# A change to a kernel

A Trainium2 kernel in raw Bass. Each change is traced through the code before it is run; then its result is given, and at the end why.

## The inputs

From the reference program:

~~~python
D_MODEL = 1024
BATCH = 1
SEQ = 256
DEPTH = 2
GRID_W = 64
CTX_LEN = 256
RWKV_HEADS = 8
RWKV_HEAD_DIM = 64
RWKV_WIDTH = RWKV_HEADS * RWKV_HEAD_DIM
DECAY_LORA = 64
AAA_LORA = 64
GATE_LORA = 128
N_DIR = 2
GN_EPS = 64e-5
MLA_HEADS = 8
QK_NOPE = 64
QK_ROPE = 32
QK_HEAD = QK_NOPE + QK_ROPE
V_HEAD = 64
MLA_WIDTH = MLA_HEADS * V_HEAD
Q_LORA = 384
KV_LORA = 128
ROPE_AXIS = QK_ROPE // 2
ROPE_THETA = 10000.0
Q_BLOCK = 128
FNO_GROUPS = 8
FNO_GROUP_DIM = 64
FNO_WIDTH = FNO_GROUPS * FNO_GROUP_DIM
N_BRANCH = 3
N_RWKV_IN = 3 * RWKV_WIDTH + N_DIR * DECAY_LORA + N_DIR * AAA_LORA + GATE_LORA
N_MLA_IN = Q_LORA + KV_LORA + QK_ROPE
N_IN = N_RWKV_IN + N_MLA_IN + FNO_WIDTH + N_BRANCH * D_MODEL
IN_SPLITS = (N_RWKV_IN, N_RWKV_IN + N_MLA_IN, N_RWKV_IN + N_MLA_IN + FNO_WIDTH)
FFN_HIDDEN = ((8 * D_MODEL + 3 * 256 - 1) // (3 * 256)) * 256
RMS_EPS = 1e-6
kernel_name = "hybrid_rwkv7_mla_fnet_dit_block"
~~~

The reference program's inputs, by name, type and shape:

~~~text
x: float32 [1, 256, 1024]
c: float32 [1, 1024]
ctx: float32 [1, 256, 1024]
c_ctx: float32 [1024]
w_mod: float32 [2, 1024, 6144]
b_mod: float32 [2, 6144]
g_norm1: float32 [2, 1024]
w_in: float32 [2, 1024, 6048]
mu_prev: float32 [2, 1920]
mu_next: float32 [2, 1920]
w0: float32 [2, 2, 512]
w2: float32 [2, 2, 64, 512]
a0: float32 [2, 2, 512]
a2: float32 [2, 2, 64, 512]
k_k: float32 [2, 512]
k_a: float32 [2, 512]
r_k: float32 [2, 8, 64]
g2: float32 [2, 128, 512]
gn_w: float32 [2, 512]
gn_b: float32 [2, 512]
w_rwkv_o: float32 [2, 512, 1024]
g_cq: float32 [2, 384]
g_ckv: float32 [2, 128]
w_uq: float32 [2, 384, 768]
w_ukv: float32 [2, 128, 1024]
g_qn: float32 [2, 96]
g_kn: float32 [2, 96]
w_mla_o: float32 [2, 512, 1024]
w_fno: float32 [2, 512, 1024]
w_out: float32 [2, 1024, 1024]
g_norm2: float32 [2, 1024]
w_ffn_in: float32 [2, 1024, 5632]
w_ffn_out: float32 [2, 2816, 1024]
~~~

## The kernel

This version passes the check below. Parts that the changes do not touch are left out, as marked.

~~~python
from contextlib import ExitStack
import concourse.bass as bass
import numpy as np
from concourse import mybir
FP32 = mybir.dt.float32
FP32R = mybir.dt.float32r
ACT = mybir.ActivationFunctionType
ALU = mybir.AluOpType
AX = mybir.AxisListType
P = 128
D = 1024
DT = D // P
SEQ = 256
CTX = 256
TOK = CTX + SEQ
DEPTH = 2
GRID_W = 64
HEADS = 8
HD = 64
PAIRS = HEADS // 2
WIDTH = HEADS * HD
NDIR = 2
Z_R, Z_K, Z_V, Z_W, Z_A, Z_G = 0, 4, 8, 12, 13, 14
Z_TILES = 15
N_RWKV_IN = Z_TILES * P
QK_NOPE, QK_ROPE = 64, 32
QK = QK_NOPE + QK_ROPE
VH = 64
# ... lines 29 to 43 left out
SLOTS = 3
SLOT = 2048
CHUNKS = 3
CHUNK_W = SLOT // 2
# ... lines 48 to 82 left out
        for part in (0, h):
# ... lines 84 to 115 left out
    def mark(self, ins):
        self.made += Signal.trips
        return ins.then_inc(self.sem, 1)
# ... lines 119 to 134 left out
def build_in(ctx, nc, ins, out):
    def sb(name, shape):
        return ctx.enter_context(nc.sbuf_tensor(name, shape, FP32))
    def sig(name):
        return Signal(ctx, nc, name)
# ... lines 140 to 159 left out
    w2_sb = sb("w2_sb", [P, WIDTH])
    a2_sb = sb("a2_sb", [P, WIDTH])
    g2_sb = sb("g2_sb", [P, WIDTH])
    DEC = [sb(f"decay_{d}", [P, PAIRS]) for d in range(NDIR)]
    BANK = ctx.enter_context(nc.psum_tensor("BANK", [P, 8, 512], FP32))
# ... lines 165 to 171 left out
    WORK0 = SLOTS * SLOT
    RING = place("RING", 0, SLOTS * SLOT).rearrange("p (s n) -> p s n", s=SLOTS)
    H0 = arena_n - 2 * DT * TOK
    W0 = H0 - 2 * CHUNKS * CHUNK_W
    WORK_N = arena_n - WORK0
    WORK = place("WORK", WORK0, WORK_N)
    HS = parts("H", H0, DT)
    WS2 = parts("W", W0, CHUNKS, CHUNK_W)
    def carve(mem, at, *shape):
        n = 1
        for s in shape:
            n *= s
        flat = mem[:, at:at + n]
        if len(shape) == 1:
            return flat
        names = "abcd"[:len(shape)]
        return flat.rearrange(f"p ({' '.join(names)}) -> p {' '.join(names)}",
                              **{k: s for k, s in zip(names[1:], shape[1:])})
# ... lines 190 to 195 left out
    class Loads:
        def __init__(self, sources):
            self.sources = sources
            self.first = ring["next"]
            self.sent = 0
            ring["next"] += len(sources)
        def start(self, sp, n):
            for i in range(self.sent, n):
                sp.dma_start(self.view(i), self.sources[i]).then_inc(slot_full[(self.first + i) % SLOTS], 16)
            self.sent = n
        def issue(self, sp, used=None, ahead=None):
            count = len(self.sources)
            self.start(sp, min(SLOTS, count))
            for i in range(SLOTS, count):
                if used(i - SLOTS):
                    sp.wait_ge(*used(i - SLOTS))
                self.start(sp, i + 1)
            if ahead:
                for i in range(min(SLOTS, len(ahead.sources))):
                    if count + i >= SLOTS and used(count + i - SLOTS):
                        sp.wait_ge(*used(count + i - SLOTS))
                    ahead.start(sp, i + 1)
        def view(self, i):
            src = self.sources[i]
            k, w = src.shape[1], src.shape[2]
            s = (self.first + i) % SLOTS
            return RING[:, s, 0:k * w].rearrange("p (k w) -> p k w", k=k)
        def arrived(self, pe, i):
            n = self.first + i
            pe.wait_ge(slot_full[n % SLOTS], 16 * (n // SLOTS + 1))
            return self.view(i)
    class Chunks:
        def __init__(self, sources, chunks, used):
            self.loads = Loads(sources)
            self.sources = sources
            self.chunks = chunks
            self.used = used
            self.early = 0
        def start(self, sp, n):
            self.loads.start(sp, n)
        def issue(self, sp, ahead=None):
            last = {load: c for c, (load, *_) in enumerate(self.chunks)}
            self.loads.issue(sp, lambda i: low_ready(last[i] + 1 - self.early) if last[i] >= self.early else None, ahead)
        def raw(self, c):
            load, k0, k, c0, w = self.chunks[c]
            return self.loads.view(load)[:, k0:k0 + k, c0:c0 + w]
        def part(self, x, c):
            _, _, k, _, w = self.chunks[c]
            return WS2[x][:, c % CHUNKS, 0:k * w].rearrange("p (k w) -> p k w", k=k)
        def make_high(self, act, c):
            self.loads.arrived(act, self.chunks[c][0])
            high_ready.mark(nc.scalar.activation(self.part(0, c), self.raw(c), ACT.Copy))
        def make_low(self, c):
            low_ready.mark(nc.vector.tensor_tensor(self.part(1, c), self.raw(c), self.part(0, c).bitcast(FP32), ALU.subtract))
        def high(self, act, c):
            if self.early <= c < len(self.chunks):
                if c >= CHUNKS:
                    act.wait_ge(*self.used(c - CHUNKS))
                self.make_high(act, c)
        def low(self, dve, c):
            if self.early <= c < len(self.chunks):
                dve.wait_ge(*high_ready(c + 1 - self.early))
                self.make_low(c)
        def arrived(self, pe, c):
            if c >= self.early:
                pe.wait_ge(*low_ready(c + 1 - self.early))
            return self.part(0, c), self.part(1, c)
        def high_ahead(self, act, before=None):
            for c in range(CHUNKS):
                if before:
                    n = len(before.chunks)
                    act.wait_ge(*before.used(max(q for q in range(n) if q % CHUNKS == c)))
                self.make_high(act, c)
        def low_ahead(self, dve, before=None):
            done = len(before.chunks) - before.early if before else 0
            for c in range(CHUNKS):
                dve.wait_ge(*high_ready(done + c + 1))
                self.make_low(c)
            return CHUNKS
    def product3(out, w, x, start, stop):
        nc.tensor.matmul(out, w[0], x[0], start=start, stop=False)
        nc.tensor.matmul(out, w[0], x[1], start=False, stop=False)
        return nc.tensor.matmul(out, w[1], x[0], start=False, stop=stop)
# ... lines 279 to 291 left out
    h_ready = sig("h_ready")
    product = sig("product")
    evacuated = sig("evacuated")
    first_cut = sig("first_cut")
# ... lines 296 to 301 stand in the diff
    dft_in = ctx.enter_context(nc.semaphore("dft_in"))
    H_DRAM = [nc.dram_tensor(f"h_{x}", [P, DT * TOK], FP32, kind="Internal").ap() for x in ("high", "low")]
    def stage():
# ... lines 305 to 318 left out
    class Modulation:
        def __init__(self, l, supers, banks, turned_bank):
            self.l, self.supers, self.banks, self.turned_bank = l, supers, banks, turned_bank
            self.loads = [(g, k) for g in supers for k in range(DT)]
            self.first = mod_sent["n"]
            mod_sent["n"] += len(self.loads)
        def load(self, sp, i):
# ... lines 326 to 328 left out
            s = (self.first + i) % MOD_SLOTS
            src = ins["w_mod"][self.l][k * P:(k + 1) * P, g * MOD_COLS:(g + 1) * MOD_COLS]
            sp.dma_start(MOD_W[:, s], src).then_inc(mod_full[s], 16)
        def multiply(self, pe, i):
            g, k = self.loads[i]
            n = self.first + i
# ... lines 335 to 352 left out
        def take(self, act, a):
            act.wait_ge(*mod_used(DT * (a + 1)))
            mod_summed.mark(nc.scalar.activation(MOD_ROWS[:, self.supers[a]], BANK[:, self.banks[a]], ACT.Copy))
    def pad_condition(pool):
        padded.mark(nc.gpsimd.memset(silu_wide, 0.0))
    def widen_condition(act):
        act.wait_ge(*padded(1))
        wide_ready.mark(nc.scalar.activation(silu_wide[:, :, 0:2], silu_c[:], ACT.Copy))
    def finish_modulation(dve, session):
        steps = 0
        for a, g in enumerate(session.supers):
# ... lines 364 to 367 left out
            if g != 1:
# ... lines 369 to 372 left out
                steps += 1
                dve.wait_ge(*mod_step(steps))
# ... lines 375 to 406 left out
    tokens = carve(WORK, 0, 4, D)
    c_rows = carve(WORK, 4 * D, P)[0:2 * DT]
# ... lines 409 to 412 left out
    def opening(session, ahead):
        with stage() as block:
            @block.sync
            def _(sp):
# ... lines 417 to 425 left out
                ahead.loads.start(sp, SLOTS)
# ... lines 427 to 472 left out
    def norm(scale, shift, t0, ahead, banks, save=False):
# ... lines 474 to 478 left out
        with stage() as block:
# ... lines 480 to 491 left out
            def _(pe):
# ... lines 493 to 497 left out
                pe.wait_ge(*low_ready(AHEAD_TILES))
                for k in range(DT):
                    i = len(segs) * (k + 1)
                    pe.wait_ge(*gate_ready(i))
                    pe.wait_ge(*h_ready(i - i // 3))
# ... lines 503 to 507 left out
            def _(dve):
# ... lines 509 to 516 left out
                for i in range(len(cells) + LAG):
# ... lines 518 to 522 left out
                    if i >= LAG and i - LAG in lows:
                        k, s = cells[i - LAG]
                        a, b = s * CTX, (s + 1) * CTX
                        dve.wait_ge(*gate_ready(i - LAG + 1))
# ... lines 527 to 529 left out
            def _(pool):
                for i, (k, s) in enumerate(cells):
                    if i % 3 == 2:
                        a, b = s * CTX, (s + 1) * CTX
                        pool.wait_ge(*gate_ready(i + 1))
# ... lines 535 to 538 left out
            def _(sp):
                if save:
                    sp.wait_ge(*h_ready(len(cells) - len(cells) // 3))
# ... lines 542 to 544 left out
        ahead.early = CHUNKS
# ... lines 546 to 590 left out
    F0 = Z_TILES * TOK
    KK = carve(WORK, F0, PAIRS, TOK)
    KD = [carve(WORK, F0 + (1 + d) * WIDTH * 4, PAIRS, TOK) for d in range(NDIR)]
# ... lines 594 to 596 left out
    WORK_USED = F0 + 9 * WIDTH * 4
# ... lines 598 to 600 left out
    def features(session):
# ... lines 602 to 608 left out
        with stage() as block:
# ... lines 610 to 626 left out
            def _(act):
# ... lines 628 to 649 left out
                for j in range(PAIRS):
                    for d in range(NDIR):
                        act.wait_ge(*gate_ready(NDIR * PAIRS + NDIR * j + d + 1))
# ... lines 653 to 656 left out
            def _(pe):
                def gates(n):
# ... lines 659 to 662 left out
                    if n >= 2:
                        pe.wait_ge(*gate_ready(2 * n - 2))
# ... lines 665 to 695 left out
                for j in range(PAIRS):
                    pe.wait_ge(*gate_ready(4 * PAIRS - 4 + j + 1))
# ... lines 698 to 704 left out
            def _(dve):
                def scan_gates(d, j):
                    dve.wait_ge(*gate_ready(NDIR * j + d + 1))
# ... lines 708 to 720 left out
                for j in range(PAIRS):
                    dve.wait_ge(*dve_sig(j + 2))
                    for d in range(NDIR):
                        dve.wait_ge(*h_ready(NDIR * j + d + 1))
# ... lines 725 to 809 left out
    def scan(context_y):
# ... lines 811 to 826 left out
        with stage() as block:
# ... lines 828 to 906 left out
            def _(dve):
# ... lines 908 to 926 left out
                def step(i, need_y, more):
# ... lines 928 to 946 left out
                    for l in range(1, LEVELS):
                        for d in range(NDIR):
# ... lines 949 to 953 left out
                            else:
                                for h in range(2):
                                    rows, cols = of_head(h, first_half(d)), later_half(d)
                                    last = nc.vector.tensor_tensor(T2[d][rows, 1, :, cols], T2[d][rows, 1, :, cols],
                                                                   pairs(4 * d + B_LT, HALF)[rows, :, cols], ALU.subtract)
# ... lines 959 to 987 left out
            def _(pe):
                def each(bank, at, width, lhs, rhs, stride=None):
                    stride = stride or width
                    for j in range(PAIRS):
                        for rows in (UP, DOWN):
                            last = nc.tensor.matmul(BANK[rows, bank, at + j * stride:at + j * stride + width],
                                                    lhs(j)[rows], rhs(j)[rows], start=True, stop=True)
# ... lines 995 to 998 left out
                def side_by_side(width, *products):
                    last = [None] * len(products)
                    for j in range(PAIRS):
                        for x, (bank, at, (rows, to), lhs, rhs, start, stop) in enumerate(products):
                            for h in range(2):
                                last[x] = nc.tensor.matmul(BANK[to[h], bank, at + j * width:at + (j + 1) * width], lhs(j)[rows[h]], rhs(j)[rows[h]],
# ... lines 1005 to 1013 left out
                def step(i, need_y, more):
# ... lines 1015 to 1082 left out
                    w_own = lambda d, first: (4 * d + B_L, 0, CROSS, lambda j: QR_KEPT[d][:, j, 0], lambda j: STATE[d][:, j], first, not first)
                    w_other = lambda d, first: (4 * d + B_L, 0, STAY_OTHER, lambda j: GRAM_X[d][:, j, 0], lambda j: V_X[d][:, j], first, not first)
                    y_own = lambda d, first: (4 * d + B_G, 0, STAY, lambda j: STATE[d][:, j], lambda j: QR_KEPT[d][:, j, 1], first, False)
                    y_other = lambda d, first: (4 * d + B_G, 0, BACK, lambda j: V_X[d][:, j], lambda j: GRAM_X[d][:, j, 1], first, False)
# ... lines 1087 to 1110 left out
                run(pe, step)
        Signal.end_stage()
    TILES = PAIRS * TOK
    OR0 = WORK0 + F0 + 3 * TILES + TOK * 2
# ... lines 1115 to 1125 stand in the diff
                ahead.start(sp, SLOTS)
                for x in range(2):
                    sp.dma_start(HS[x].bitcast(FP32).rearrange("p k t -> p (k t)"), H_DRAM[x]).then_inc(h_back, 16)
                sp.wait_ge(h_back, 32 * (l + 1))
            @block.tensor
            def _(pe):
                for j in range(PAIRS):
                    sums.mark(nc.tensor.matmul(BANK[:, j, 0:n], head_ones[:], Y[:, j, t0:], start=True, stop=True))
                for j in range(PAIRS):
                    pe.wait_ge(*scaled(j + 1))
                    product.mark(nc.tensor.matmul(BANK[:, 4 + j, 0:n], head_ones[:], A1[:, j, t0:], start=True, stop=True))
                for j in range(PAIRS):
# ... lines 1138 to 1140 left out
                    last = nc.tensor.matmul(BANK[0:HEADS, 0, 0:n], pick_heads[:, j], A2[:, j, t0:], start=(j == 0), stop=(j == PAIRS - 1))
# ... lines 1142 to 1146 left out
                for j in range(PAIRS):
                    h_ready.mark(nc.tensor.matmul(BANK[:, j, 0:n], spread_heads[:, j], head_rows[:, 0:n], start=True, stop=True))
            @block.scalar
            def _(act):
# ... lines 1151 to 1161 stand in the diff
                for j in range(PAIRS):
                    dve_sig.mark(nc.vector.tensor_tensor(A1[:, j, t0:], KD[0][:, j, t0:], KD[1][:, j, t0:], ALU.add))
                    dve.wait_ge(*dve_sig(3 * j + 1))
                    dve_sig.mark(nc.vector.tensor_scalar(A1[:, j, t0:], A1[:, j, t0:], v("r_k", j), None, ALU.mult))
                    dve.wait_ge(*dve_sig(3 * j + 2))
                    scaled.mark(nc.vector.tensor_tensor(A1[:, j, t0:], A1[:, j, t0:], Z[:, Z_R + j, t0:], ALU.mult))
                    dve.wait_ge(*sums(j + 1))
                    dve_sig.mark(nc.vector.scalar_tensor_tensor(Y[:, j, t0:], BANK[:, j, 0:n], -1.0 / HD, Y[:, j, t0:], ALU.mult, ALU.add))
                c = 3 * PAIRS
# ... lines 1171 to 1176 stand in the diff
                dve.wait_ge(*dve_sig(c))
                merged.mark(nc.vector.reciprocal(head_rows[:, 0:n], head_rows[:, 0:n]))
                for j in range(PAIRS):
                    dve.wait_ge(*h_ready(j + 1))
# ... lines 1181 to 1183 left out
                    c += 1
                    dve_sig.mark(nc.vector.scalar_tensor_tensor(Y[:, j, t0:], Y[:, j, t0:], v("gn_b", j), A3[:, j, t0:], ALU.add, ALU.add))
                    dve.wait_ge(*dve_sig(c))
# ... lines 1187 to 1194 stand in the diff
    KHD = carve(WORK, (5 + HEADS) * TOK, HEADS, TOK)
    VT = carve(WORK, (5 + 2 * HEADS) * TOK, 4, WIDTH)
    OM1 = (9 + 2 * HEADS) * TOK
    O_M = [place("o_mla_high", WORK0, TILES, FP32R).rearrange("p (k t) -> p k t", t=TOK),
           place("o_mla_low", WORK0 + OM1, TILES, FP32R).rearrange("p (k t) -> p k t", t=TOK)]
    assert WORK0 + OM1 + TILES <= OR0, (OM1, OR0)
    M1 = OR0 - WORK0 + 2 * TILES
    MT = carve(WORK, M1, 4, TOK)
    assert WORK0 + M1 + 5 * TOK <= W0, (M1, W0)
# ... lines 1204 to 1212 left out
    def mla_project(l, w, ahead):
        groups = (((3,), KV_LORA, "g_ckv"), ((2, 0, 1), Q_LORA, "g_cq"))
        sq = carve(WORK, 5 * TOK, 6, TOK)
        with stage() as block:
            @block.sync
            def _(sp):
                w.issue(sp, ahead)
            @block.tensor
            def _(pe):
                def sum_group(g, first):
                    tiles = groups[g][0]
                    for i, m in enumerate(tiles):
                        pe.wait_ge(*squares(first + i + 1))
                        last = nc.tensor.matmul(BANK[:, 5 + g], ones[:], sq[:, m], start=(i == 0), stop=(i == len(tiles) - 1))
                    sums.mark(last)
                for c, m in enumerate(MLA_ORDER):
                    wm = w.arrived(pe, c)
                    rows = P if m < 4 else QK_ROPE
                    for k in range(DT):
                        last = product3(BANK[0:rows, m], [x[:, k] for x in wm], [x[:, k] for x in HS], k == 0, k == DT - 1)
# ... lines 1233 to 1238 left out
            def _(act):
# ... lines 1240 to 1242 left out
                for c in range(CHUNKS):
                    w.high(act, c)
                for c, m in enumerate(MLA_ORDER):
                    rows = P if m < 4 else QK_ROPE
# ... lines 1247 to 1249 left out
                    evacuated.mark(nc.scalar.activation(ZM[0:rows, m], BANK[0:rows, m], ACT.Copy))
                    w.high(act, c + CHUNKS)
# ... lines 1252 to 1274 left out
    Q_SCALE = carve(WORK, M1 + 4 * TOK + 256, 2, HEADS, 4)
    def mla_heads(l, tq, loads):
        U = 2 * HEADS
# ... lines 1278 to 1284 left out
        inverse = carve(WORK, M1 + 4 * TOK, 2, 4, HEADS)
        means = carve(WORK, M1 + 4 * TOK + 320, TOK)[0:HEADS]
        q_tiles = slice(tq // P, 4)
        assert WORK0 + M1 + 5 * TOK + 320 <= W0
        V_BANKS = (1, 2, 4, 5)
        with stage() as block:
            @block.tensor
            def _(pe):
# ... lines 1293 to 1326 left out
                for h in range(HEADS + 1):
# ... lines 1328 to 1331 left out
                    if h >= 1:
# ... lines 1333 to 1341 left out
                        if h >= 3:
                            pe.wait_ge(*gate_ready(h - 1))
                        elif h == 1:
                            pe.wait_ge(*gate_ready(1))
# ... lines 1346 to 1351 left out
                pe.wait_ge(*gate_ready(HEADS + 1))
                turn_sums(1)
                for t, bank in enumerate(V_BANKS):
                    pe.wait_ge(*(evacuated(U - 2 + t) if t < 2 else key_scaled(HEADS - 3 + t)))
# ... lines 1356 to 1358 left out
            def _(act):
                act.wait_ge(*first_cut(1))
                act_sig.mark(nc.scalar.activation(k_rope, KHD[ROPE, 0], ACT.Copy, scale=g_head[ROPE, 1:2]))
                for x in range(2):
                    act_sig.mark(nc.scalar.activation(sq(x)[ROPE], KHD[ROPE, 0], ACT.Square))
                for u in range(U):
                    h = u % HEADS
                    t = tq if is_q(u) else 0
                    rows = slice(0, QK if is_q(u) else QK_NOPE)
# ... lines 1368 to 1370 left out
                    squares.mark(nc.scalar.activation(sq(u)[rows, t:], BANK[rows, u % 3, t:], ACT.Square))
                    out, g = (QH, 0) if is_q(u) else (KHD, 1)
                    evacuated.mark(nc.scalar.activation(out[rows, h, t:], BANK[rows, u % 3, t:], ACT.Copy, scale=g_head[rows, g:g + 1]))
# ... lines 1374 to 1378 left out
                for t, bank in enumerate(V_BANKS):
                    act.wait_ge(*rows_turned(t + 1))
                    slot_used.mark(nc.scalar.activation(VT[:, t], BANK[:, bank], ACT.Copy))
            @block.vector
            def _(dve):
# ... lines 1384 to 1386 left out
                gate_ready.mark(nc.vector.tensor_tensor(turned(0)[ROPE], BANK[ROPE, 6, 0:SEQ], sin[ROPE], ALU.mult))
# ... lines 1388 to 1393 left out
                for h in range(HEADS):
# ... lines 1395 to 1400 left out
                    elif h == 0:
                        dve.wait_ge(*h_ready(2))
                    gate_ready.mark(nc.vector.tensor_tensor(turned(h), BANK[0:QK, 6 + h % 2, 0:SEQ], sin, ALU.mult))
                dve.wait_ge(*sums(U))
# ... lines 1405 to 1412 left out
            def _(pool):
                pool.wait_ge(*act_sig(3))
                pool.wait_ge(*gate_ready(1))
                h_ready.mark(nc.gpsimd.tensor_tensor(k_rope[:, CTX:], k_rope[:, CTX:], cos[ROPE], ALU.mult))
                pool.wait_ge(*h_ready(1))
                h_ready.mark(nc.gpsimd.tensor_tensor(k_rope[:, CTX:], k_rope[:, CTX:], turned(0)[ROPE], ALU.add))
                pool.wait_ge(*h_ready(2))
# ... lines 1420 to 1422 left out
                for h in range(HEADS):
                    x = QH[0:QK, h, CTX:]
                    pool.wait_ge(*gate_ready(h + 2))
# ... lines 1426 to 1429 left out
    def attention(tq, ahead):
        units = [(h, q) for h in range(HEADS) for q in range(tq // P, TOK // P)]
        U = len(units)
        keys = lambda u: TOK if units[u][1] * P >= CTX else CTX
        PR = lambda u: MT[:, u % 2]
# ... lines 1435 to 1440 stand in the diff
                ahead.start(sp, len(ahead.sources))
            @block.tensor
            def _(pe):
                for u in range(-2, U + 2):
                    if u + 2 < U:
# ... lines 1446 to 1450 left out
                    if u >= 2:
                        h, q = units[u - 2]
                        rows = slice((h % 2) * VH, (h % 2 + 1) * VH)
# ... lines 1454 to 1457 left out
                        for k in range(n):
                            last = nc.tensor.matmul(BANK[rows, 4 + u % 2, 0:P], VT[:, k, h * VH:(h + 1) * VH], PTR(u - 2)[:, k * P:(k + 1) * P],
                                                    start=(k == 0), stop=(k == n - 1))
                        sums.mark(last)
                    if 1 <= u <= U:
# ... lines 1463 to 1469 left out
            def _(dve):
                c = 0
                for u in range(-1, U + 2):
                    if 1 <= u <= U:
                        dve.wait_ge(*squares(u))
                        c += 1
# ... lines 1476 to 1481 stand in the diff
                        dve_sig.mark(nc.vector.reduce_max(stat[:, 0, u + 1:u + 2], BANK[:, SCORES[(u + 1) % 4], 0:keys(u + 1)], AX.X))
                        dve.wait_ge(*dve_sig(c))
                        h, q = units[u + 1]
                        gate_ready.mark(nc.vector.tensor_tensor(stat[:, 1, u + 1:u + 2], stat[:, 0, u + 1:u + 2], Q_SCALE[:, 1, h, q:q + 1], ALU.mult))
                    if u >= 2:
                        h, q = units[u - 2]
# ... lines 1488 to 1495 stand in the diff
                for u in range(U + 1):
                    if u < U:
                        act.wait_ge(*gate_ready(u + 1))
                        if u >= 2:
                            act.wait_ge(*rows_turned(u - 1))
# ... lines 1501 to 1511 stand in the diff
    OF0 = 4 * TILES
    O_F = parts("o_fourier", WORK0 + OF0, PAIRS)
    assert OF0 + 2 * TILES <= OM1
    dft_feature = carve(WORK, M1, 2 * P)
    dft_token = carve(WORK, M1 + 2 * P, 2, 2 * SEQ)
# ... lines 1517 to 1520 left out
    def fourier(l, t0, w, ahead):
        n = TOK - t0
        tiles = list(range(t0 // P, 4))
        with stage() as block:
            @block.sync
            def _(sp):
                sp.dma_start(dft_feature, ins["dft_feature"]).then_inc(dft_in, 16)
                sp.dma_start(dft_token, ins["dft_token"].rearrange("(t p) n -> p t n", p=P)).then_inc(dft_in, 16)
                w.issue(sp, ahead)
            @block.tensor
            def _(pe):
                for m in range(PAIRS):
                    wm = w.arrived(pe, m)
                    for k in range(DT):
                        last = product3(BANK[:, m, 0:n], [x[:, k] for x in wm], [x[:, k, t0:] for x in HS], k == 0, k == DT - 1)
# ... lines 1536 to 1546 left out
                for m in range(PAIRS):
                    for s in range(t0 // CTX, 2):
# ... lines 1549 to 1551 left out
                        for part in range(2):
                            for t in range(2):
                                last = nc.tensor.matmul(BANK[:, i % 4, 0:SEQ], UF[:, m, 2 * s + t, part * P:(part + 1) * P],
                                                        dft_token[:, t, part * SEQ:(part + 1) * SEQ],
                                                        start=(part == 0 and t == 0), stop=(part == 1 and t == 1))
# ... lines 1557 to 1559 left out
            def _(act):
                for c in range(PAIRS):
                    w.high(act, c)
                for m in range(PAIRS):
                    act.wait_ge(*product(m + 1))
                    evacuated.mark(nc.scalar.activation(ZF[:, m, t0:], BANK[:, m, 0:n], ACT.Copy))
                i = 0
                for m in range(PAIRS):
                    for t in tiles:
# ... lines 1569 to 1579 stand in the diff
                        dve.wait_ge(*sums(i + 1))
                        o = [x[:, m, s * SEQ:(s + 1) * SEQ] for x in O_F]
                        dve_sig.mark(nc.vector.tensor_copy(o[0], BANK[:, i % 4, 0:SEQ]))
# ... lines 1583 to 1589 stand in the diff
             place("merge_low", WORK0 + M1, DT * TOK, FP32R).rearrange("p (k t) -> p k t", t=TOK)]
    TMP = place("merge_tiles", WORK0 + 3 * TILES, 4 * TOK).rearrange("p (k t) -> p k t", t=TOK)
    assert WORK0 + M1 + DT * TOK <= W0, (WORK0 + M1 + DT * TOK, W0)
    steps = [(mm, b) for mm in range(DT // 2) for b in range(3)]
    def merge_weights(l):
        wi = ins["w_in"][l]
        sources, chunks = [], []
        for i, (mm, b) in enumerate(steps):
            c = C_GATE + b * D + mm * 2 * P
            wo = ins[("w_rwkv_o", "w_mla_o", "w_fno")[b]][l]
# ... lines 1600 to 1611 stand in the diff
                w.issue(sp, ahead)
            @block.tensor
            def _(pe):
                for i, (mm, b) in enumerate(steps):
                    for m in range(2):
                        u = 2 * i + m
                        wg = w.arrived(pe, 3 * i + m)
                        if i > 0:
                            pe.wait_ge(*gate_ready(u - 1))
                        for k in range(DT):
                            last = product3(BANK[:, m, 0:n], [x[:, k] for x in wg], [x[:, k, t0:] for x in HS], k == 0, k == DT - 1)
                        pe_sig.mark(last)
                    wo = w.arrived(pe, 3 * i + 2)
                    for m in range(2):
                        u = 2 * i + m
                        if i > 0:
                            pe.wait_ge(*scaled(u - 1))
                        for k in range(PAIRS):
# ... lines 1630 to 1635 stand in the diff
                    w.high(act, c)
                for i, (mm, b) in enumerate(steps):
                    for m in range(2):
                        u = 2 * i + m
                        act.wait_ge(*pe_sig(u + 1))
                        w.high(act, 3 * (i + 1) + m)
                        if u >= 2:
                            act.wait_ge(*scaled(u - 1))
# ... lines 1644 to 1655 stand in the diff
                    w.low(dve, c)
# ... lines 1657 to 1662 stand in the diff
                        dve.wait_ge(*product(u + 1))
                        if b == 0:
                            if mm > 0:
                                dve.wait_ge(*h_ready(2 * (mm - 1) + m + 1))
# ... lines 1667 to 1669 left out
                    if b == 2:
                        for m in range(2):
                            dve.wait_ge(*merged(2 * mm + m + 1))
# ... lines 1673 to 1679 stand in the diff
                    for m in range(2):
                        u = 2 * i + m
                        if b > 0:
# ... lines 1683 to 1686 left out
        ahead.early = CHUNKS
# ... lines 1688 to 1697 left out
    def project_out(l, t0, w, ahead):
        n = TOK - t0
        with stage() as block:
            @block.sync
            def _(sp):
                w.issue(sp, ahead)
            @block.tensor
# ... lines 1705 to 1711 stand in the diff
            def _(act):
                for c in range(DT):
                    w.high(act, c)
            @block.vector
            def _(dve):
                for c in range(CHUNKS):
                    w.low(dve, c)
                for m in range(DT):
                    dve.wait_ge(*product(m + 1))
                    add_to_stream(dve, m, m, 2, t0, evacuated.mark)
                    w.low(dve, m + CHUNKS)
        Signal.end_stage()
    HID = parts("hidden", WORK0, FT)
    FTMP = place("ffn_tiles", WORK0 + 2 * FT * TOK, 2 * TOK).rearrange("p (k t) -> p k t", t=TOK)
    assert WORK0 + 2 * FT * TOK + 2 * TOK <= W0, (W0,)
# ... lines 1727 to 1733 left out
    def ffn_in(l, t0, w, ahead):
        n = TOK - t0
        tile = lambda u: FTMP[:, u % 2, 0:n]
        with stage() as block:
            @block.sync
            def _(sp):
                w.issue(sp, ahead)
            @block.tensor
            def _(pe):
                for c in range(AHEAD_TILES):
                    (product if c % 2 else pe_sig).count(pe)
                for u in range(FT):
                    for g in range(2):
# ... lines 1747 to 1749 left out
                        if u >= 2:
                            pe.wait_ge(*(gate_ready if g == 0 else scaled)(u - 1))
                        for k in range(DT):
                            last = product3(BANK[:, 2 * g + u % 2, 0:n], [x[:, k] for x in wm], [x[:, k, t0:] for x in HS], k == 0, k == DT - 1)
                        (pe_sig if g == 0 else product).mark(last)
            @block.scalar
            def _(act):
                for c in range(CHUNKS):
                    w.high(act, c)
                for u in range(FT):
                    act.wait_ge(*pe_sig(u + 1))
                    w.high(act, 2 * u + CHUNKS)
                    if u >= 2:
                        act.wait_ge(*evacuated(u - 1))
                    gate_ready.mark(nc.scalar.activation(tile(u), BANK[:, u % 2, 0:n], ACT.Silu))
                    w.high(act, 2 * u + 1 + CHUNKS)
                    act.wait_ge(*scaled(u + 1))
                    merged.mark(nc.scalar.activation(HID[0][:, u, t0:], tile(u), ACT.Copy))
                ahead.high_ahead(act, w)
            @block.vector
            def _(dve):
                for c in range(CHUNKS):
                    w.low(dve, c)
                for u in range(FT):
                    w.low(dve, 2 * u + CHUNKS)
                    dve.wait_ge(*gate_ready(u + 1))
                    dve.wait_ge(*product(u + 1))
                    scaled.mark(nc.vector.tensor_tensor(tile(u), tile(u), BANK[:, 2 + u % 2, 0:n], ALU.mult))
                    w.low(dve, 2 * u + 1 + CHUNKS)
                    dve.wait_ge(*merged(u + 1))
                    evacuated.mark(nc.vector.tensor_tensor(HID[1][:, u, t0:], tile(u), HID[0][:, u, t0:].bitcast(FP32), ALU.subtract))
                ahead.low_ahead(dve, w)
        ahead.early = CHUNKS
        Signal.end_stage()
    HALF_CHUNKS = FT // 2
    def ffn_out_weights(l):
        wo = ins["w_ffn_out"][l].rearrange("(k p) n -> p k n", p=P)
        sources, chunks = [], []
        for x in range(2):
            for k in range(0, FT, 4):
                chunks += [(len(sources), kk, 2, 0, D // 2) for kk in range(0, min(4, FT - k), 2)]
                sources.append(wo[:, k:min(k + 4, FT), x * (D // 2):(x + 1) * (D // 2)])
        def used(c):
            x, at = divmod(c, HALF_CHUNKS)
            return product(4 * (x + 1)) if at == HALF_CHUNKS - 1 else slot_used(c + 1 - x)
        return Chunks(sources, chunks, used)
    def ffn_out(l, t0, w, session, ahead):
# ... lines 1797 to 1803 left out
        with stage() as block:
            @block.sync
            def _(sp):
                if not session:
                    w.issue(sp)
                else:
# ... lines 1810 to 1813 left out
                    last = {load: c for c, (load, *_) in enumerate(w.chunks)}
                    for x in range(SLOTS, len(w.sources)):
                        if last[x - SLOTS] >= w.early:
                            sp.wait_ge(*low_ready(last[x - SLOTS] + 1 - w.early))
# ... lines 1818 to 1824 left out
                    for x in range(SLOTS):
                        sp.wait_ge(*low_ready(last[len(w.sources) - SLOTS + x] + 1 - w.early))
                        ahead.loads.start(sp, x + 1)
            @block.tensor
            def _(pe):
                for c in range(2 * HALF_CHUNKS):
# ... lines 1831 to 1836 left out
                    for kk in range(2):
                        k = 2 * at + kk
                        for m in range(4):
                            last = product3(BANK[:, 4 * x + m, 0:n], [y[:, kk, m * P:(m + 1) * P] for y in wk], [y[:, k, t0:] for y in HID],
# ... lines 1841 to 1856 left out
            def _(act):
                if session:
                    widen_condition(act)
                for c in range(2 * HALF_CHUNKS):
                    w.high(act, c)
                    if session and c == HALF_CHUNKS // 2 + CHUNKS:
                        session.take(act, 0)
                    if session and c == HALF_CHUNKS + CHUNKS - 2:
# ... lines 1865 to 1868 left out
            def _(dve):
                for c in range(2 * HALF_CHUNKS):
                    w.low(dve, c)
                    if session and c == 3 + CHUNKS:
# ... lines 1873 to 1890 left out
        t0 = CTX if l == DEPTH - 1 else 0
# ... lines 1892 to 1945 left out
~~~

## The check

Each version is built for the chip and then run in the instruction-level simulator with its race detector on. The run must end, and the outputs must be finite and agree with the reference within bounds. A version can fail by a data race, a semaphore race, a deadlock, NaN or inf, wrong values, a read of memory that it has not written, or a refusal by the build. The simulator fills memory that was never written with NaN and refuses most reads of bytes that still belong to an earlier tile.

## Change 1, to the kernel above

~~~diff
--- before.py
+++ after.py
@@ -296,6 +296,7 @@
     gate_ready = sig("gate_ready")
     merged = sig("merged")
     high_ready = sig("weights_high")
+    o_high = sig("branch_output_high")
     low_ready = sig("weights_low")
     h_saved = ctx.enter_context(nc.semaphore("h_saved"))
     h_back = ctx.enter_context(nc.semaphore("h_back"))
@@ -1115,11 +1116,12 @@
     O_R = parts("o_rwkv", OR0, PAIRS)
     def rwkv_output(l, t0, ahead):
         n = TOK - t0
-        A1 = carve(WORK, F0 + 6 * WIDTH * 4, PAIRS, TOK)
-        A2 = carve(WORK, F0 + 7 * WIDTH * 4, PAIRS, TOK)
+        A1 = carve(WORK, F0 + 23 * TOK, PAIRS, TOK)
+        A2 = carve(WORK, F0 + 27 * TOK, PAIRS, TOK)
+        assert WORK0 + F0 + 31 * TOK <= W0
         head_rows = carve(WORK, F0 + 5 * WIDTH * 4 + 2 * TOK, TOK)[0:HEADS]
-        A3 = carve(WORK, F0 + 8 * WIDTH * 4, PAIRS, TOK)
-        A4 = carve(WORK, WORK_USED, PAIRS, TOK)
+        A3 = KK
+        A4 = KD[0]
         with stage() as block:
             @block.sync
             def _(sp):
@@ -1151,11 +1153,12 @@
                 for j in range(PAIRS):
                     act.wait_ge(*dve_sig(3 * j + 3))
                     squares.mark(nc.scalar.activation(A2[:, j, t0:], Y[:, j, t0:], ACT.Square))
+                ahead.high_ahead(act)
                 act.wait_ge(*merged(1))
                 inverse_rms.mark(nc.scalar.activation(head_rows[:, 0:n], head_rows[:, 0:n], ACT.Sqrt))
                 for j in range(PAIRS):
                     act.wait_ge(*gate_ready(j + 1))
-                    high_ready.mark(nc.scalar.activation(O_R[0][:, j, t0:], A4[:, j, t0:], ACT.Copy))
+                    o_high.mark(nc.scalar.activation(O_R[0][:, j, t0:], A4[:, j, t0:], ACT.Copy))
             @block.vector
             def _(dve):
                 c = 0
@@ -1171,6 +1174,7 @@
                 for j in range(PAIRS):
                     dve.wait_ge(*product(j + 1))
                     evacuated.mark(nc.vector.tensor_tensor(A3[:, j, t0:], BANK[:, 4 + j, 0:n], Z[:, Z_V + j, t0:], ALU.mult))
+                ahead.low_ahead(dve)
                 dve.wait_ge(*sums(PAIRS + 1))
                 c += 1
                 dve_sig.mark(nc.vector.tensor_scalar(head_rows[:, 0:n], BANK[0:HEADS, 0, 0:n], 1.0 / HD, GN_EPS, ALU.mult, ALU.add))
@@ -1187,8 +1191,9 @@
                     dve.wait_ge(*product(PAIRS + j + 1))
                     gate_ready.mark(nc.vector.tensor_tensor(A4[:, j, t0:], Y[:, j, t0:], BANK[:, 4 + j, 0:n], ALU.mult))
                 for j in range(PAIRS):
-                    dve.wait_ge(*high_ready(j + 1))
+                    dve.wait_ge(*o_high(j + 1))
                     nc.vector.tensor_tensor(O_R[1][:, j, t0:], A4[:, j, t0:], O_R[0][:, j, t0:].bitcast(FP32), ALU.subtract)
+        ahead.early = CHUNKS
         Signal.end_stage()
     ZM = carve(WORK, 0, 5, TOK)
     QH = carve(WORK, 5 * TOK, HEADS, TOK)
@@ -1435,6 +1440,7 @@
         PTR = lambda u: MT[:, 2 + u % 2]
         stat = carve(WORK, M1 + 4 * TOK, 3, 2 * len(units) + 1)
         SCORES = (0, 1, 6, 7)
+        split_at = {U // 2 + 2 * c: c for c in range(CHUNKS)}
         with stage() as block:
             @block.sync
             def _(sp):
@@ -1476,6 +1482,9 @@
                         dve_sig.mark(nc.vector.reciprocal(stat[:, 2, 2 * u - 1:2 * u], stat[:, 2, 2 * u - 2:2 * u - 1]))
                         dve.wait_ge(*dve_sig(c))
                         scaled.mark(nc.vector.tensor_scalar(PR(u - 1)[:, 0:keys(u - 1)], PR(u - 1)[:, 0:keys(u - 1)], stat[:, 2, 2 * u - 1:2 * u], None, ALU.mult))
+                    if u in split_at:
+                        dve.wait_ge(*high_ready(split_at[u] + 1))
+                        ahead.make_low(split_at[u])
                     if u + 1 < U:
                         dve.wait_ge(*product(u + 2))
                         c += 1
@@ -1488,8 +1497,8 @@
                         rows = slice((h % 2) * VH, (h % 2 + 1) * VH)
                         dve.wait_ge(*sums(u - 1))
                         o = [x[rows, h // 2, q * P:(q + 1) * P] for x in O_M]
-                        high_ready.mark(nc.vector.tensor_copy(o[0], BANK[rows, 4 + u % 2, 0:P]))
-                        dve.wait_ge(*high_ready(u - 1))
+                        o_high.mark(nc.vector.tensor_copy(o[0], BANK[rows, 4 + u % 2, 0:P]))
+                        dve.wait_ge(*o_high(u - 1))
                         evacuated.mark(nc.vector.tensor_tensor(o[1], BANK[rows, 4 + u % 2, 0:P], o[0].bitcast(FP32), ALU.subtract))
             @block.scalar
             def _(act):
@@ -1501,11 +1510,14 @@
                         h, q = units[u]
                         squares.mark(nc.scalar.activation(PR(u)[:, 0:keys(u)], BANK[:, SCORES[u % 4], 0:keys(u)], ACT.Exp, bias=stat[:, 1, u:u + 1],
                                                           scale=Q_SCALE[:, 0, h, q:q + 1], accum_out=stat[:, 2, 2 * u:2 * u + 1]))
+                    if u + 1 in split_at:
+                        ahead.make_high(act, split_at[u + 1])
                     if u >= 1:
                         act.wait_ge(*rows_turned(u))
                         if u >= 3:
                             act.wait_ge(*sums(u - 2))
                         turned_out.mark(nc.scalar.activation(PTR(u - 1)[:, 0:keys(u - 1)], BANK[:, 2 + (u - 1) % 2, 0:keys(u - 1)], ACT.Copy))
+        ahead.early = CHUNKS
         Signal.end_stage()
     ZF = carve(WORK, TILES, PAIRS, TOK)
     UF = carve(WORK, 2 * TILES, PAIRS, 4, 2 * P)
@@ -1569,11 +1581,14 @@
                         act.wait_ge(*rows_turned(i + 1))
                         turned_out.mark(nc.scalar.activation(UF[:, m, t], BANK[:, 4 + i % 4, 0:2 * P], ACT.Copy))
                         i += 1
-                ahead.high_ahead(act, w)
+                    if m < CHUNKS:
+                        act.wait_ge(*w.used(max(q for q in range(PAIRS) if q % CHUNKS == m)))
+                        ahead.make_high(act, m)
             @block.vector
             def _(dve):
                 for c in range(PAIRS):
                     w.low(dve, c)
+                ahead.low_ahead(dve, w)
                 i = 0
                 for m in range(PAIRS):
                     for s in range(t0 // CTX, 2):
@@ -1583,7 +1598,6 @@
                         dve.wait_ge(*dve_sig(i + 1))
                         scaled.mark(nc.vector.tensor_tensor(o[1], BANK[:, i % 4, 0:SEQ], o[0].bitcast(FP32), ALU.subtract))
                         i += 1
-                ahead.low_ahead(dve, w)
         ahead.early = CHUNKS
         Signal.end_stage()
     MERGE = [place("merge_high", WORK0 + TILES, DT * TOK, FP32R).rearrange("p (k t) -> p k t", t=TOK),
@@ -1600,12 +1614,15 @@
             sources += [k_tiles(wi, c, c + 2 * P), k_tiles(wo, mm * 2 * P, (mm + 1) * 2 * P)]
             chunks += [(2 * i, 0, DT, 0, P), (2 * i, 0, DT, P, P), (2 * i + 1, 0, PAIRS, 0, 2 * P)]
         return Chunks(sources, chunks, lambda c: pe_sig(c // 3 * 2 + c % 3 + 1) if c % 3 < 2 else product(c // 3 * 2 + 2))
+    OUT_EARLY = DT - 2
     def merge(l, t0, w, ahead):
         n = TOK - t0
         branch = (O_R, O_M, O_F)
         gate = lambda u: TMP[:, u % 2, 0:n]
         total = lambda m: TMP[:, 2 + m, 0:n]
         adds = lambda i: sum(2 for x in steps[:i] if x[1] > 0)
+        final = len(steps) - 1
+        split = len(w.chunks) - w.early
         with stage() as block:
             @block.sync
             def _(sp):
@@ -1630,6 +1647,12 @@
                             last = product3(BANK[:, 2 + m, 0:n], [x[:, k, m * P:(m + 1) * P] for x in wo], [x[:, k, t0:] for x in branch[b]],
                                             k == 0, k == PAIRS - 1)
                         product.mark(last)
+                pe.wait_ge(*low_ready(split + 1))
+                pe.wait_ge(*gate_ready(2 * final + 1))
+                pe.wait_ge(*h_ready(OUT_EARLY))
+                first = [ahead.part(x, 0) for x in range(2)]
+                for k in range(OUT_EARLY):
+                    product3(BANK[:, 0, 0:n], [x[:, k] for x in first], [x[:, k, t0:] for x in MERGE], k == 0, False)
             @block.scalar
             def _(act):
                 for c in range(CHUNKS):
@@ -1644,12 +1667,17 @@
                             if adds(i) and steps[i - 1][1] > 0:
                                 act.wait_ge(*pool_sig(adds(i - 1) + m + 1))
                         gate_ready.mark(nc.scalar.activation(gate(u), BANK[:, m, 0:n], ACT.Sigmoid))
+                    if i == final:
+                        for c in range(2):
+                            act.wait_ge(*w.used(3 * final + c))
+                            ahead.make_high(act, c)
                     if b == 2:
                         for m in range(2):
                             act.wait_ge(*pool_sig(adds(i) + m + 1))
                             merged.mark(nc.scalar.activation(MERGE[0][:, 2 * mm + m, t0:], total(m), ACT.Copy))
                     w.high(act, 3 * (i + 1) + 2)
-                ahead.high_ahead(act, w)
+                act.wait_ge(*w.used(3 * final + 2))
+                ahead.make_high(act, 2)
             @block.vector
             def _(dve):
                 for c in range(CHUNKS):
@@ -1657,6 +1685,10 @@
                 for i, (mm, b) in enumerate(steps):
                     for m in range(2):
                         w.low(dve, 3 * (i + 1) + m)
+                    if i == final:
+                        for c in range(2):
+                            dve.wait_ge(*high_ready(split + c + 1))
+                            ahead.make_low(c)
                     for m in range(2):
                         u = 2 * i + m
                         dve.wait_ge(*gate_ready(u + 1))
@@ -1673,7 +1705,8 @@
                             h_ready.mark(nc.vector.tensor_tensor(MERGE[1][:, 2 * mm + m, t0:], total(m),
                                                                  MERGE[0][:, 2 * mm + m, t0:].bitcast(FP32), ALU.subtract))
                     w.low(dve, 3 * (i + 1) + 2)
-                ahead.low_ahead(dve, w)
+                dve.wait_ge(*high_ready(split + 3))
+                ahead.make_low(2)
             @block.gpsimd
             def _(pool):
                 for i, (mm, b) in enumerate(steps):
@@ -1705,7 +1738,7 @@
             def _(pe):
                 for m in range(DT):
                     wm = w.arrived(pe, m)
-                    for k in range(DT):
+                    for k in range(OUT_EARLY if m == 0 else 0, DT):
                         last = product3(BANK[:, m, 0:n], [x[:, k] for x in wm], [x[:, k, t0:] for x in MERGE], k == 0, k == DT - 1)
                     product.mark(last)
             @block.scalar
~~~

### Trace

**Step 1. The hunks.**
- `o_high`: a new signal.
- `rwkv_output`: A1 and A2 move to F0+23·TOK and F0+27·TOK. A3 becomes `KK`, A4 becomes `KD[0]`. The first three MLA weight chunks are split here into WS2, `O_R` goes on `o_high`, and `early` becomes 3.
- `attention`: `split_at` splits the three first Fourier chunks mid-loop, `O_M` goes on `o_high`, and `early` becomes 3.
- `fourier`: ACT's splits for merge move into the UF loop, and DVE's move ahead of the O_F loop.
- `merge`: the three `ahead` splits are spread over the final step and the tail. PE starts `project_out`'s tile 0 in bank 0 for k = 0..5.
- `project_out`: tile 0 runs only k = 6, 7.

**Step 2. Space in `rwkv_output`.** With TOK = 512, TILES = 4·TOK and WIDTH·4 = 4·TOK. Offsets from F0 in TOK units:
- KK 0–4, KD[0] 4–8, KD[1] 8–12.
- O_R 14–22, as `OR0 = WORK0 + F0 + 3 * TILES + TOK * 2` gives, with two parts of 4.
- head_rows 22–23, A1 23–27, A2 27–31.

None of the printed ranges meet. WS2 starts at W0, and the new assertion demands WORK0 + 46·TOK ≤ W0. Merge already demands M1 + 8·TOK = 45·TOK. `arena_n` is left out, and the remaining 512 words are not added up here; nothing printed contradicts the assertion. The old A4 at 36–40 is gone, so it cannot meet the WS2 writes.

**Step 3. Are KK and KD[0] still live when overwritten?** A1 reads both KD parts in the first DVE loop, and DVE waits `dve_sig(3 * j + 1)` after each sum. A4 is written two loops later on the same engine, so those reads are complete. No printed line of this stage reads KK. The placement of Y is in left-out lines. The passing code reads both KD parts here after Y was made, so Y does not share KD[0]; whether it shares KK is not shown.

**Step 4. Signals in `rwkv_output`.** ACT runs the squares (needing `dve_sig(3 * j + 3)`), then `high_ahead(act)` with no `before`, giving `high_ready` 1..3. SP issues those loads first, with `ahead.start(sp, SLOTS)`. DVE's `low_ahead(dve)` has `done` = 0 and waits for 1, 2, 3. Could ACT be waiting for DVE at that point? `act.wait_ge(*merged(1))` comes after the splits, and DVE marks `merged` after its lows, so there is no cycle. Without `o_high`, `high_ready(j + 1)` would be met by weight splits; the separate signal gives `o_high(j + 1)` exactly O_R's j-th write.

**Step 5. `mla_project` with early = 3.** `w.high(act, c)` for c = 0..2 does nothing. At c = 0 of the order loop chunk 3 waits `used(0)` and is high 1. PE's `arrived` subtracts `early`, and SP's lambda returns None for loads consumed in the earlier stage. The DVE lines are left out, but `low` carries the same subtraction.

**Step 6. `attention`.** For tq = 0, U = 32 and splits fall at u = 16, 18, 20. For tq = 256, U = 16 and they fall at 8, 10, 12. First one with U = 32: ACT at u = 15 waits `gate_ready(16)`, marked by DVE at u = 14, does the Exp, then `make_high(…, 0)`. DVE at u = 16 first waits `squares(16)`, the same Exp, then `high_ready(1)`. ACT needs only DVE iterations up to 14 before that mark. The middle and last splits repeat this at 17/18 and 19/20, counts 2 and 3. `o_high(u - 1)` at u = 2 is 1 and at u = 33 is 32, matching one mark per unit. `stat` takes 3·65 = 195 words, below Q_SCALE at +256, and WS2 is above the asserted range. SP starts all Fourier loads first, so ACT's load wait can be met.

**Step 7. `fourier`.** Four chunks, three early, so only chunk 3 is split: high 1, low 1. ACT then makes 2, 3, 4 after m = 0, 1, 2. The last users of WS2 slots 0, 1, 2 are chunks 3, 1, 2, which `max(q … q % CHUNKS == m)` selects. DVE's `done` = 4 − 3 = 1, so it waits for 2, 3, 4.

Can the earlier DVE position block ACT? ACT waits `rows_turned(i + 1)`, and the printed PE order puts the sums in a later loop. DVE produces nothing the printed UF part consumes before `dve_sig`/`scaled`. PE's waits at 1536–1546 are left out; the banks used there, 4 + i % 4, are emptied by ACT alone. No cycle shows.

**Step 8. Merge counts.** There are 12 steps and 36 chunks, early 3, so `split` = 33 and `final` = 11. Merge's own splits are 33 highs and 33 lows. ACT adds highs 34 and 35 in step 11 and 36 at the end. DVE waits 34, 35, then `split + 3` = 36. All agree.

Slots: `used(33)` = `pe_sig(23)`, `used(34)` = `pe_sig(24)`, `used(35)` = `product(24)`. These are the last readers of slots 0, 1, 2. SP's ahead loads wait for lows of merge chunks, at most low 33, made at DVE's step 10.

Deadlock test in step 11: ACT's gates u = 22, 23 wait `scaled(21)` and `scaled(22)`, from step 10. It then makes highs 34, 35. DVE meets them before its products, then reaches `scaled`, which feeds the pool and ACT's `merged`. PE's products 23 and 24 need only chunk 35, low 33, made at the end of step 10. No circular wait.

**Step 9. The early matmuls.** PE waits `low_ready(34)` (chunk 0 low, its high before that), `gate_ready(23)` (ACT's read of bank 0 for u = 22) and `h_ready(6)`. Does 6 cover k = 0..5? `h_ready` is marked per 2·mm + m after `merged` of the same tile, so six marks cover MERGE high and low of tiles 0..5. DVE's remaining PSUM reads are in banks 2 and 3, and gate u = 23 uses bank 1, so the Trainium skill's PSUM page, which forbids two engines in one bank and quadrant at once, is respected.

**Step 10. Does the accumulation survive the stage boundary?** k = 0 clears the bits with start True. All later ones, including k = 6, 7 in `project_out`, have start False, as `k == 0` never holds there. The skill's PSUM page says a matmul without `first_mm` adds where the bit is set. Bank 0 sees no other printed start between, and PE matmuls complete in order. Stop comes only with k = 7, and DVE reads after `product(1)`. Tile 0's weights sit in WS2 slot 0; chunk 3 overwrites it only after `used(0)`, through `w.high`. n and t0 are the same in both stages.

**Step 11. Weighing.** No printed line yields a fault. The riskiest new access is the reading of MERGE and WS2 slot 0 by the early matmuls into bank 0, closed by `pe.wait_ge(*low_ready(split + 1))`, `gate_ready(2 * final + 1)` and `h_ready(OUT_EARLY)`. The residue is the unseen `arena_n` and Y's place. The forecast is that the version passes.

Verdict before the run: it passes the check (chance of passing: 80 in 100).

### Result

The version passed the check. It also gave the right result on a Trainium2 chip.

## Why change 1 passed

A near version failed with a data race:

~~~text
RaceCondition: Single-core race (core 0)
WRITE(W_high_53) without proper synchronization with prior op WRITE(WORK_50) which is DVE instruction #431, but this WRITE is only synchronized with DVE instructions through #430.
Prior Instruction I-7339 : DVE TensorTensor wait:S[product]>=32 out=[dt.float32@WORK_50_set+24064:[[38048, 128], [1, 512]]] in=[dt.float32@BANK_set+2048:[[4096, 128], [1, 512]], dt.float32@WORK_50_set+4096:[[38048, 128], [1, 512]]] op=AluOpType.mult  update:S[evacuated]++1
[cut]
~~~

From that version to this one:

~~~diff
--- before.py
+++ after.py
@@ -1117,9 +1117,10 @@
     def rwkv_output(l, t0, ahead):
         n = TOK - t0
-        A1 = carve(WORK, F0 + 6 * WIDTH * 4, PAIRS, TOK)
-        A2 = carve(WORK, F0 + 7 * WIDTH * 4, PAIRS, TOK)
+        A1 = carve(WORK, F0 + 23 * TOK, PAIRS, TOK)
+        A2 = carve(WORK, F0 + 27 * TOK, PAIRS, TOK)
+        assert WORK0 + F0 + 31 * TOK <= W0
         head_rows = carve(WORK, F0 + 5 * WIDTH * 4 + 2 * TOK, TOK)[0:HEADS]
-        A3 = carve(WORK, F0 + 8 * WIDTH * 4, PAIRS, TOK)
-        A4 = carve(WORK, WORK_USED, PAIRS, TOK)
+        A3 = KK
+        A4 = KD[0]
         with stage() as block:
             @block.sync
~~~

The first MLA weight chunks are now split inside `rwkv_output`, so WS2 is written while this stage still uses its scratch. WS2 must therefore not overlap that scratch.

The message gives a WORK row of 38048 words. From the code, W0 − WORK0 is 38048 − 8192 − 6144 = 23712.

The near version kept `A3 = carve(WORK, F0 + 8 * WIDTH * 4, PAIRS, TOK)`, at 7680 + 16384 = 24064, the printed output offset. That lies inside WS2. Before `ahead.high_ahead(act)`, ACT had waited for DVE only up to `dve_sig(3 * j + 3)` with j = 3, likely #430. The write of A3, #431, comes next and nothing orders it with ACT's `W_high` write. Old A4 (26112 to 28160) and the last 352 words of A2 also lay in WS2.

In the passing version `A3 = KK` and `A4 = KD[0]` reuse low memory, and A1 and A2 end at F0 + 31·TOK = 23552, 160 words below WS2. `assert WORK0 + F0 + 31 * TOK <= W0` guards that. KD[0] is overwritten two DVE loops after its read, past `dve_sig(3 * j + 1)`.

Before the change this stage made no split, so the same placement met no WS2 write here. The deciding rule, that unordered writes by two engines to shared bytes are a race, comes from the message; the placements come from the code, and the row length that fixes W0 comes from the message.

The trace in hindsight. Step 2 decided it: it laid the scratch out below W0 and saw that old A4 would meet the WS2 writes. It did not mention old A3, the buffer in the message, or the tail of old A2. Step 11 ranked the merge matmuls as the main risk instead.

Step 8 is false in "PE's products 23 and 24 need only chunk 35": the code also has `pe.wait_ge(*scaled(u - 1))`, so they need scaled(21) and scaled(22), both from step 10. There is still no cycle.

The pass settles the doubt about 512 words (160 words stay free beyond them) and, for this check, whether Y shares KK. Steps 3, 5 and 7 rested partly on left-out lines.

To carry over. When a weight split is moved into an earlier stage, compute its destination range and compare it with every scratch buffer that stage still writes or reads, including those whose lines the move does not touch.
